# A change to a kernel

A Trainium2 kernel in raw Bass. Each change is traced through the code before it is run; then its result is given, and at the end why.

## The inputs

From the reference program:

~~~python
D_MODEL = 1024
BATCH = 1
SEQ = 1024
DEPTH = 1
N_MLA_HEADS = 4
MLA_NOPE_DIM = 64
MLA_ROPE_DIM = 32
MLA_QK_DIM = MLA_NOPE_DIM + MLA_ROPE_DIM
MLA_V_DIM = 64
MLA_Q_RANK = 384
MLA_KV_RANK = 256
MLA_WIDTH = N_MLA_HEADS * MLA_V_DIM
N_FOX_HEADS = 4
FOX_HEAD_DIM = 64
FOX_WIDTH = N_FOX_HEADS * FOX_HEAD_DIM
FOX_FORGET_BIAS_INIT = 3.0
S5_GROUPS = 16
S5_GROUP_CH = 16
S5_STATE = 64
S5_WIDTH = S5_GROUPS * S5_GROUP_CH
N_BRANCHES = 3
BRANCH_WIDTH = 256
D_FF = 2816
CONV_WIDTH = 3
Q_BLOCK = 128
ROPE_THETA = 10000.0
NORM_EPS = 1e-6
NEG_INF = -1e30
IN_WIDTHS = (MLA_Q_RANK, MLA_KV_RANK, MLA_ROPE_DIM,
             FOX_WIDTH, FOX_WIDTH, FOX_WIDTH, N_FOX_HEADS,
             S5_WIDTH, N_BRANCHES * D_MODEL)
D_IN = sum(IN_WIDTHS)
kernel_name = "hybrid_mla_fox_s5_gated_trunk"
~~~

The reference program's inputs, by name, type and shape:

~~~text
x: float32 [1, 1024, 1024]
positions: int32 [1, 1024]
attn_norm_g: float32 [1, 1024]
w_in: float32 [1, 1024, 4772]
q_lat_norm_g: float32 [1, 384]
w_uq: float32 [1, 384, 4, 96]
kv_lat_norm_g: float32 [1, 256]
w_ukv: float32 [1, 256, 4, 128]
mla_q_norm_g: float32 [1, 96]
mla_k_norm_g: float32 [1, 96]
fox_q_norm_g: float32 [1, 64]
fox_k_norm_g: float32 [1, 64]
fox_f_bias: float32 [1, 4]
s5_lambda_re: float32 [1, 16, 64]
s5_lambda_im: float32 [1, 16, 64]
s5_b_re: float32 [1, 16, 64, 16]
s5_b_im: float32 [1, 16, 64, 16]
s5_c_re: float32 [1, 16, 16, 64]
s5_c_im: float32 [1, 16, 16, 64]
s5_d: float32 [1, 16, 16]
s5_log_step: float32 [1, 16]
s5_w_glu: float32 [1, 256, 256]
s5_b_glu: float32 [1, 256]
w_branch: float32 [1, 3, 256, 1024]
w_out: float32 [1, 1024, 1024]
ffn_norm_g: float32 [1, 1024]
w_up: float32 [1, 1024, 5632]
ffn_conv_w: float32 [1, 3, 5632]
w_down: float32 [1, 2816, 1024]
~~~

## The kernel

This version passes the check below. Parts that the changes do not touch are left out, as marked.

~~~python
from contextlib import ExitStack
import math
import numpy as np
import concourse.bass as bass
from concourse import mybir
F32 = mybir.dt.float32
F32R = mybir.dt.float32r
BF16 = mybir.dt.bfloat16
I32 = mybir.dt.int32
ALU = mybir.AluOpType
ACT = mybir.ActivationFunctionType
AX = mybir.AxisListType
P = 128
T, D, KD = 1024, 1024, 8
TT = T // P
BANK = 512
# ... lines 17 to 20 left out
FH, FD = 4, 64
GR, GC, ST = 16, 16, 64
# ... lines 23 to 27 left out
KR = FD + 2 * FH + 2
# ... lines 29 to 61 left out
def setup(nc, ctx, ins):
# ... lines 63 to 76 left out
    m.R = m.sb("split_arena", [P, RW], F32R)
# ... lines 78 to 82 left out
    def split_in_f(name, off, n):
        return nc.alloc_sbuf_tensor_at(name, [P, n], F32R, offset=f_at + 4 * off)[:]
    m.plain_in_r, m.split_in_f = plain_in_r, split_in_f
    m.bf16_in_r = lambda name, off, n: nc.alloc_sbuf_tensor_at(name, [P, n], BF16, offset=r_at + 4 * off)[:]
    m.ident = m.sb("ident", [P, P])
# ... lines 88 to 98 left out
    m.ps = ctx.enter_context(nc.psum_tensor("ps", [P, 8, BANK], F32))
# ... lines 100 to 105 left out
    m.scr_act = nc.dram_tensor("scr_act", (FF // P, P, T), F32, kind="Internal").ap()
    m.scr_lat = nc.dram_tensor("scr_lat", (P, TT * 672), F32, kind="Internal").ap()
    return m
def f32(ap):
    return ap.bitcast(F32)
class NormAndTurn:
    def __init__(self, m, tag, gain, squares_to, scaled_to):
        self.m, self.gain, self.squares_to, self.scaled_to = m, gain, squares_to, scaled_to
        self.rows = cols(m.F, 0, TT, D)
# ... lines 115 to 146 left out
    def turn(self, pe, fills):
        for n in fills:
            half, k = divmod(n, KD)
            if k == 0:
                pe.wait_ge(self.scaled, 4 * half + 4)
            if n >= 4:
                pe.wait_ge(self.done, n - 3)
            for j in range(4):
                t = self.m.nc.tensor.transpose(self.m.ps[:, n % 4, j * P:(j + 1) * P],
                                               self.scaled_to[:, 4 * half + j, k * P:(k + 1) * P], self.m.ident[:])
            t.then_inc(self.turned, 1)
# ... lines 158 to 170 left out
def stage_load_norm_project(m):
# ... lines 172 to 272 left out
        at = 0
# ... lines 274 to 302 left out
        at = slice(t * ndim, (t + 1) * ndim)
# ... lines 304 to 356 left out
        for half in range(2):
# ... lines 358 to 408 left out
    def scalar(act):
# ... lines 410 to 412 left out
        at = 44
# ... lines 414 to 417 left out
        def split(c, half):
            if c == 0:
                act.wait_ge(raw_in[1], 16)
                src = raw[1]
            else:
                act.wait_ge(raw_in[half], (32, 80)[half])
                act.wait_ge(pair_mm, mm_of(5))
                src = quarter[half]
# ... lines 426 to 485 left out
        def pair():
# ... lines 487 to 531 left out
    def vector(dve):
        step = m.dve_step.on(dve)
        V = nc.vector
# ... lines 535 to 576 left out
        def split(c, half):
            dve.wait_ge(w_hi_done, FIRST_SPLITS if c == 0 else b_split(6) + 1 + half)
            src = raw[1] if c == 0 else quarter[half]
# ... lines 580 to 589 left out
        def first_sum():
            dve.wait_ge(nrm.done, 2 * KD)
            for cut, to in ((slice(0, 2), spare), (slice(2, 4), s_sum[1][:, 2:4])):
                step(V.tensor_tensor(to, a11[0][:, cut], a21[0][:, cut], ALU.subtract))
                step(V.tensor_tensor(to, to, a11[1][:, cut], ALU.add))
                ins = V.tensor_tensor(to, to, a21[1][:, cut], ALU.subtract)
# ... lines 596 to 636 left out
        def pair():
            low, high, whole = slice(0, 2), slice(2, 4), slice(0, 4)
# ... lines 639 to 750 left out
class GateFill:
# ... lines 752 to 756 left out
        at = 2 * KD * T
# ... lines 758 to 761 left out
        self.w_in, self.hi, self.lo, self.half_mm, self.out, self.stored = (
            m.lasting_sem(f"gate_{n}") for n in ("w_in", "hi", "lo", "mm", "out", "stored"))
        self.at = {"pe": 0, "act": 0}
# ... lines 765 to 785 left out
    def tensor(self, pe, n):
        m, nc = self.m, self.m.nc
        for i in range(self.at["pe"], self.at["pe"] + n):
# ... lines 789 to 797 left out
            src = (m.h_hi, m.h_lo, m.h_hi)[which]
# ... lines 799 to 857 left out
    hi = slice(VD * (h % 2), VD * (h % 2) + VD)
    lo = slice(VD - VD * (h % 2), 2 * VD - VD * (h % 2))
    return vv[h][:, :, hi], vv[h][:, :, lo]
class Attention:
# ... lines 862 to 880 left out
        self.at = {f: n for n, f in enumerate(fills)}
# ... lines 882 to 904 left out
    def turn(self, pe, f):
        nc, m, x = self.m.nc, self.m, self.fills[f]
        if f >= 2:
            pe.wait_ge(self.lo, f - 1)
        bank = m.ps[:, 4 + f % 2, :]
        if x[0] == "p":
            _, s, a, n = x
            for j in range(n):
                tr = nc.tensor.transpose(bank[:, j * P:(j + 1) * P], self.p_buf[s % 2][:, (a + j) * P:(a + j + 1) * P], m.ident[:])
        else:
            what, h, half = x
            if h == 0:
                self.ready(pe, what, half)
            elif self.rows_ready:
                self.rows_ready(pe, what, h)
            src = self.q_of if what == "q" else self.k_of
            for j in range(4):
                tr = nc.tensor.transpose(bank[0:self.kd, j * P:(j + 1) * P], src(h, 4 * half + j), m.ident[:])
        tr.then_inc(self.turned, 1)
# ... lines 924 to 948 left out
        first, second = self.kept_at(2 * p), self.kept_at(2 * p + 1)
# ... lines 950 to 998 left out
        what, h, half = x
        to = self.q_t if what == "q" else self.k_t
# ... lines 1001 to 1011 left out
        (hi, _), src = self.place(f)
        gain = self.gain["qk".index(x[0])] if self.gain and x[0] in "qk" else 1.0
        self.m.nc.scalar.activation(hi, src, ACT.Copy, scale=gain).then_inc(self.hi, 1)
# ... lines 1015 to 1025 left out
        h, half = divmod(g, 2)
# ... lines 1027 to 1030 left out
        h, half, main, other = self.out_rows(g)
# ... lines 1032 to 1036 left out
        h, half, _, _ = self.out_rows(g)
# ... lines 1038 to 1087 left out
        V = self.m.nc.vector
# ... lines 1089 to 1093 left out
        (hi, lo), src = self.place(f)
# ... lines 1095 to 1102 left out
        h, half, main, _ = self.out_rows(g)
# ... lines 1104 to 1107 left out
        h, half, _, _ = self.out_rows(g)
# ... lines 1109 to 1147 left out
class PairedScores(Attention):
# ... lines 1149 to 1154 left out
    def turn(self, pe, f):
        nc, m, x = self.m.nc, self.m, self.fills[f]
        if f >= 2:
            pe.wait_ge(self.lo, f - 1)
        bank = m.ps[:, 4 + f % 2, :]
        if x[0] == "p":
            _, s, a, n = x
            for j in range(n):
                tr = nc.tensor.transpose(bank[:, j * P:(j + 1) * P], self.p_buf[s % 2][:, (a + j) * P:(a + j + 1) * P], m.ident[:])
        else:
            what, h, half = x
            if h == 0:
                self.ready(pe, what, half)
            rows, first = (KR, 0) if what == "q" else (FD, FH)
            for j in range(4):
                tr = nc.tensor.transpose(bank[0:rows, j * P:(j + 1) * P], m.aug[:, 4 * half + j, first + h, 0:rows], m.ident[:])
        tr.then_inc(self.turned, 1)
# ... lines 1172 to 1181 left out
        keys, at = (i + 1) * P, slice(i * P, (i + 1) * P)
# ... lines 1183 to 1191 left out
    def place(self, f):
# ... lines 1193 to 1195 left out
        cut, bank = slice(x[2] * BANK, (x[2] + 1) * BANK), self.m.ps[:, 4 + f % 2, :]
# ... lines 1197 to 1209 left out
        (hi, _), src = self.place(f)
        gain = self.gain_of(f, KR if x[0] == "q" else FD)
        self.m.nc.scalar.activation(hi, src, ACT.Copy, scale=gain).then_inc(self.hi, 1)
# ... lines 1213 to 1222 left out
        (hi, lo), src = self.place(f)
# ... lines 1224 to 1230 left out
def stage_fox(m):
# ... lines 1232 to 1296 left out
    def tensor(pe):
        pe.wait_ge(m.fox_bias, 2)
        pe.wait_ge(m.fox_aug_ready, 1)
        for t in range(TT):
            tr = nc.tensor.transpose(m.ps[0:KR - FD, 1 + t // 4, t % 4 * P:(t % 4 + 1) * P], aug[:, t, FH, FD:KR], m.ident[:])
        tr.then_inc(bias_turned, 1)
# ... lines 1303 to 1314 left out
    V = nc.vector
# ... lines 1316 to 1318 left out
        step(V.scalar_tensor_tensor(out=ang, in0=turns, scalar=-part, in1=ang, op0=ALU.mult, op1=ALU.add))
    step(V.tensor_scalar(ang, ang, PI32, -PI32, ALU.min, ALU.max))
    step(V.scalar_tensor_tensor(out=absang, in0=ang, scalar=-1.0, in1=ang, op0=ALU.mult, op1=ALU.min))
    return V.tensor_scalar(absang, absang, math.pi / 2, None, ALU.add)
def stage_mla(m, proj, fox, fox_att):
# ... lines 1324 to 1336 left out
    kept = m.plain_in_r("mla_rope", W0 + 6 * T, 512)
# ... lines 1338 to 1358 left out
    pos_t_done, q_sq, k_sq, sq_read, rows, late_rows, tables_moved = (m.sem(f"mla_{n}") for n in (
# ... lines 1360 to 1367 left out
    def rows_ready(pe, what, h):
        if h == 1:
            pe.wait_ge(rows, 1 + "qk".index(what))
        else:
            pe.wait_ge(late_rows, 2 * (h - 2) + 1 + "qk".index(what))
    def scale(which, h, half, V=nc.vector, step=m.dve_step):
# ... lines 1374 to 1383 left out
    def rope(which, h, tiles, sn, cs, tmp, V=nc.vector, step=m.dve_step):
# ... lines 1385 to 1396 left out
    def later_head(pool, h):
        pool.wait_ge(tables_moved, 2)
        for which in (1, 0):
            scale(which, h, None, nc.gpsimd, m.pool_step)
            rope(which, h, slice(0, TT), *moved[0:2], moved[2:4], nc.gpsimd, m.pool_step).then_inc(late_rows, 1)
            pool.wait_ge(late_rows, 2 * (h - 2) + 2 - which)
    def later(dve, s, first):
# ... lines 1404 to 1408 left out
        for h, which, turned in LATER[s]:
            if turned:
                rope(which, h, slice(0, TT), kept_rope[:, 0], kept_rope[:, 1], [kept_tmp[:, i] for i in range(2)]).then_inc(rows, 1)
# ... lines 1412 to 1418 left out
    J = GR // 2
# ... lines 1420 to 1423 left out
    m.s5_rows_in, m.s5_c_in, m.s5_b_in = (m.lasting_sem(f"s5_{n}_in") for n in ("rows", "c", "b"))
# ... lines 1425 to 1545 left out
    def tensor(pe):
# ... lines 1547 to 1550 left out
        nc.tensor.transpose(m.ps[:, 5, 0:TT], pos8[0:TT, :], m.ident[0:TT, 0:TT]).then_inc(pos_t_done, 1)
        pe.wait_ge(fill.out, 2 * FOX_UNITS + 1)
        pe.wait_ge(fox_att.o_sum, 2 * FH)
        for f in range(10):
# ... lines 1555 to 1560 left out
            for j in range(4):
                tr = nc.tensor.transpose(m.ps[:, f % 4, j * P:(j + 1) * P], lat[:, 4 * half + j, r * P:(r + 1) * P], m.ident[:])
            tr.then_inc(filled, 1)
# ... lines 1564 to 1593 left out
        V = nc.vector
# ... lines 1595 to 1668 left out
def s5(m, past, mla_att):
    nc = m.nc
    J = GR // 2
# ... lines 1672 to 1692 left out
    at = [16640]
# ... lines 1694 to 1702 left out
    rows = m.s5_rows + [cols(m.F, 14848, P)[0:J]]
# ... lines 1704 to 1712 left out
    ps = m.ps
# ... lines 1714 to 1718 left out
        first = 8 * (bank % 2) + bank // 2
# ... lines 1720 to 1770 left out
    def scalar(act):
        A = nc.scalar.activation
# ... lines 1773 to 1775 left out
        A(stp, stp, ACT.Exp).then_inc(s["exp1"], 1)
# ... lines 1777 to 1780 left out
        A(e9, a9, ACT.Exp).then_inc(s["sc9"], 1)
        A(l_im, p9, ACT.Sin).then_inc(s["sc9"], 1)
        A(l_re, t9, ACT.Sin).then_inc(s["sc9"], 1)
        for n in range(4):
            f, e = divmod(n, 2)
            act.wait_ge(s["u_ps"], 2 * f + 2)
            A(u_t[:, 8 * f:8 * f + 8, HALF_ROWS[e]], ps[:, 2 + 2 * e + f, :].rearrange("p (g c) -> p g c", c=ST), ACT.Copy).then_inc(s["u_cp"], 1)
        fill.scalar(act, S5_FIRST_HALVES * HALF_UNIT - UNIT // 2 - HALF_UNIT)
        fill.copy_made(act)
        for n in range(4):
            i, e = divmod(n, 2)
            act.wait_ge(s["w_ps"], 2 * i + 2)
            A(w_t[i][:, :, HALF_ROWS[e]], ps[:, 4 + i + 2 * e, :].rearrange("p (j c) -> p j c", c=ST), ACT.Copy).then_inc(s["w_cp"], 1)
        act.wait_ge(s["tab_a"], 1)
        A(tab[1], tab[1], ACT.Sin).then_inc(s["tab_s"], 1)
        A(tab[0], tab[0], ACT.Sin).then_inc(s["tab_s"], 1)
        fill.scalar(act, S5_SECOND - S5_LAST)
        fill.copy_made(act)
        for n, f in enumerate(BANK_ORDER):
            act.wait_ge(s["y_ps"], 2 * (n // 2 + 1))
            dst = y[:, :, groups_of(f), :].rearrange("p s g h -> p g s h")
            A(dst, ps[:, 4 + f, :].rearrange("p (g s h) -> p g s h", g=4, s=CH), ACT.Gelu_apprx_tanh).then_inc(s["y_cp"], 1)
        fill.scalar(act, S5_LAST)
        fill.copy_made(act)
    def glu_scalar(act):
        A = nc.scalar.activation
        for f in range(5):
            if f < 4:
# ... lines 1809 to 1811 left out
                A(sg[f % 2], ps[:, 4 + f, :], ACT.Sigmoid, bias=m.b_glu[:, f // 2:f // 2 + 1]).then_inc(s["g_sg"], 1)
            if f:
                mt, half = divmod(f - 1, 2)
                act.wait_ge(s["g_y"], f)
                A(m.br_hi[:, 4 + mt, half * BANK:(half + 1) * BANK], y_out(f - 1), ACT.Copy).then_inc(s["g_hi"], 1)
    def tensor(pe, between):
        I = m.ident
# ... lines 1819 to 1822 left out
        for i in range(3):
            tr = nc.tensor.transpose(ps[:, 7, i * J:(i + 1) * J], rows[i], I[0:J, 0:J])
        tr.then_inc(s["row_t"], 1)
# ... lines 1826 to 1830 left out
        for g in range(GR):
            for e, r in enumerate(HALF_ROWS):
                tr = nc.tensor.transpose(ps[:, 2 + 2 * e + g // 8, g % 8 * ST:(g % 8 + 1) * ST], u[r, g].rearrange("p s h -> p (s h)"), I[r, r])
                if g % 8 == 7:
                    tr.then_inc(s["u_ps"], 1)
# ... lines 1836 to 1838 left out
        for n in range(2 * J):
            i, j = divmod(n, J)
            for e, r in enumerate(HALF_ROWS):
                tr = nc.tensor.transpose(ps[:, 4 + i + 2 * e, j * ST:(j + 1) * ST], w[i][r, j].rearrange("p s h -> p (s h)"), I[r, r])
                if j == J - 1:
                    tr.then_inc(s["w_ps"], 1)
# ... lines 1845 to 1847 left out
        for j in range(J):
            for i, mat in enumerate((m_re, m_im)):
                for g2, r in enumerate(HALF_ROWS):
                    bank, cut = bank_of(2 * j + g2)
# ... lines 1852 to 1866 left out
        for g in range(GR):
            bank, cut = bank_of(g)
            nc.tensor.matmul(ps[:, 4 + bank, cut], u_t[:, g, :], toep[:, g, :], start=(cut.start == 0), stop=False, skip_group_check=True)
        pe.wait_ge(s["s_rdy"], 1)
        for j in range(J):
            for i, mat in enumerate((m_re, m_im)):
                for g2, r in enumerate(HALF_ROWS):
                    bank, cut = bank_of(2 * j + g2)
# ... lines 1875 to 1880 left out
        for mt in range(2):
            for st in range(CH):
                for e, r in enumerate(HALF_ROWS):
                    tr = nc.tensor.transpose(ps[:, 4 + 2 * mt + e, st * ST:(st + 1) * ST], y[r, st, 8 * mt:8 * mt + 8, :].rearrange("p g h -> p (g h)"), I[r, r])
                    if st == CH - 1:
                        tr.then_inc(s["yt_ps"], 1)
# ... lines 1887 to 1896 left out
    def vector(dve):
        step = m.dve_step.on(dve)
        V = nc.vector
        TTo, TS, STT = V.tensor_tensor, V.tensor_scalar, V.scalar_tensor_tensor
        dve.wait_ge(m.s5_rows_in, 48)
        V.tensor_copy(rows[2].rearrange("j (g p) -> j g p", g=2),
# ... lines 1903 to 1968 left out
        step(V.tensor_reduce(mask16, m.ident[:].rearrange("p (a h) -> p h a", h=GC), AX.X, ALU.add))
# ... lines 1970 to 1975 left out
        for n, f in enumerate(BANK_ORDER):
            dve.wait_ge(s["k_ps"], 2 * (n // 2 + 1))
            o = kk[:, groups_of(f), :]
            src = ps[:, f, :].rearrange("p (g n) -> p g n", g=4)
            step(V.tensor_copy(o[:, :, GC:], src[:, :, GC:]))
            TTo(o[:, :, 0:GC], src[:, :, 0:GC], dmat[:, groups_of(f), :], ALU.add).then_inc(s["k_cp"], 1)
# ... lines 1982 to 2014 left out
        for f in range(4):
            mt, half = divmod(f, 2)
# ... lines 2017 to 2020 left out
        for f in range(5):
            if f < 4:
                dve.wait_ge(s["g_sg"], f + 1)
                cut = slice(f % 2 * BANK, (f % 2 + 1) * BANK)
                TTo(y_out(f), y_t[:, f // 2].rearrange("p c s -> p (c s)")[:, cut], sg[f % 2], ALU.mult).then_inc(s["g_y"], 1)
            if f:
                mt, half = divmod(f - 1, 2)
                cut = slice(half * BANK, (half + 1) * BANK)
# ... lines 2029 to 2035 left out
class UpProjection:
# ... lines 2037 to 2039 left out
    HK = KD // 2
    PAIRS = FF // P
    def __init__(self, m):
        self.m = m
        HK, HT = self.HK, BANK
        blk = lambda b: m.R[:, b * T:b * T + HT]
        late = lambda b: m.R[:, b * T + HT:(b + 1) * T]
        self.w = {j: tuple(blk(2 * (j - 1) + i).rearrange("p (k f) -> p k f", f=P) for i in range(2)) for j in range(1, 8)}
        self.s = [m.plain_in_r(f"up_s{b}", b * T, HT).rearrange("p (k f) -> p k f", f=P) for b in (14, 15)]
# ... lines 2049 to 2054 stand in the diff
        self.conv = [cols(m.F, (2 + i) * T, T) for i in range(2)]
        self.gated = [cols(m.F, (4 + i) * T, T) for i in range(2)]
        self.w_in = [m.sem(f"up_in{i}") for i in range(2)]
        self.hi = {j: m.sem(f"up_w{j}_hi") for j in range(1, 8)}
        self.lo = {j: m.sem(f"up_w{j}_lo") for j in range(1, 8)}
# ... lines 2060 to 2066 left out
        self.src = m.ins["w_up"][0].rearrange("(h k p) n -> p h k n", p=P, h=2)
        self.mids = 0
    def bank(self, name, i):
        return self.m.ps[:, self.BANK_OF[name][i % 2], :]
    def load(self, sp, i):
        for g in range(2):
            at = g * FF + i * P
            sp.dma_start(self.raw[i % 2][:, g], self.src[:, :, :, at:at + P]).then_inc(self.w_in[i % 2], 16)
# ... lines 2075 to 2088 left out
    def copy_p1(self, act, i):
# ... lines 2090 to 2092 left out
        self.m.nc.scalar.activation(self.p1, self.bank("a", i), ACT.Copy).then_inc(self.p1_out, 1)
    def copy_u2(self, act, i):
# ... lines 2095 to 2097 left out
        self.m.nc.scalar.activation(self.u2, self.bank("a", i), ACT.Copy).then_inc(self.u2_out, 1)
    def copy_p7(self, act, i):
# ... lines 2100 to 2102 left out
        self.m.nc.scalar.activation(self.p7, self.bank("c", i), ACT.Copy).then_inc(self.p7_out, 1)
    def copy_u4(self, act, i):
# ... lines 2105 to 2107 left out
        self.m.nc.scalar.activation(self.u4, self.bank("a", i), ACT.Copy).then_inc(self.u4_out, 1)
    def copy_c12(self, act, i):
# ... lines 2110 to 2112 left out
        self.m.nc.scalar.activation(self.up[0][:, BANK:], self.bank("a", i), ACT.Copy).then_inc(self.c12, 1)
    def tap(self, j, g, i):
        at = 44 * j + g * self.PAIRS + i
# ... lines 2116 to 2133 left out
        V, raw = self.m.nc.vector, self.raw[i % 2]
# ... lines 2135 to 2138 left out
        V.scalar_tensor_tensor(out=self.s[0], in0=raw[:, 1, 0], scalar=-1.0, in1=raw[:, 1, 1], op0=ALU.mult, op1=ALU.subtract).then_inc(self.s_done[1], 1)
        dve.wait_ge(self.s_done[1], i + 1)
        V.scalar_tensor_tensor(out=self.s[1], in0=self.s[0], scalar=-1.0, in1=raw[:, 0, 0], op0=ALU.mult, op1=ALU.subtract).then_inc(self.s_done[2], 1)
    def weight_sums_second(self, dve, i):
        V, raw = self.m.nc.vector, self.raw[i % 2]
# ... lines 2144 to 2149 left out
    def add_c11(self, dve, i):
# ... lines 2151 to 2154 left out
        self.m.nc.vector.tensor_tensor(self.up[0][:, 0:BANK], self.bank("b", i), self.p1, ALU.add).then_inc(self.c11, 1)
    def add_c21(self, dve, i):
        dve.wait_ge(self.mm[4], i + 1)
        dve.wait_ge(self.u2_out, i + 1)
        self.m.nc.vector.tensor_tensor(self.up[1][:, 0:BANK], self.bank("c", i), self.u2, ALU.add).then_inc(self.c21, 1)
# ... lines 2160 to 2166 left out
        up, c = self.up[g], self.conv[g]
        V = self.m.nc.vector
        dve.wait_ge((self.scaled_g, self.scaled_v)[g], i + 1)
        V.scalar_tensor_tensor(out=c[:, 1:], in0=up[:, 0:T - 1], scalar=self.tap(1, g, i), in1=c[:, 1:], op0=ALU.mult, op1=ALU.add).then_inc(self.mid, 1)
        self.mids += 1
        dve.wait_ge(self.mid, self.mids)
        V.scalar_tensor_tensor(out=c[:, 2:], in0=up[:, 0:T - 2], scalar=self.tap(0, g, i), in1=c[:, 2:], op0=ALU.mult,
                               op1=ALU.add).then_inc((self.conv_g, self.conv_v)[g], 1)
# ... lines 2175 to 2180 left out
    def product(self, pe, j, i, parts=range(HK)):
# ... lines 2182 to 2188 left out
        o = self.bank(self.SUMS[j], i)
# ... lines 2190 to 2195 left out
class DownProjection:
# ... lines 2197 to 2206 left out
        self.m, self.up = m, up
# ... lines 2208 to 2211 left out
        self.at = {"a21": 0, "b12": H, "b22": 2 * H, "a11": 3 * H, "b11": 4 * H, "a22": 5 * H}
# ... lines 2213 to 2217 left out
        self.hi, self.lo, self.mm, self.summed, self.copied, self.added, self.last, self.saved = (
            m.sem(f"down_{n}") for n in ("hi", "lo", "mm", "summed", "copied", "added", "last", "saved"))
# ... lines 2220 to 2224 left out
        for what, first, per, count in (("s3", 19, 2, C), ("t3", 20, 2, C), ("t2", 28, 2, C), ("s2", 29, 2, C), ("t4", 41, 1, HF),
                                        ("s1", 50, 2, C), ("t1", 51, 2, C), ("s4", 63, 1, HF)):
# ... lines 2227 to 2234 left out
    def pair(self, n):
        j, k = self.ORDER[n // self.HF], n % self.HF
        at = {x: y + k * BANK for x, y in self.at.items()}
# ... lines 2238 to 2254 left out
    def load_slot(self, sp, j, k):
# ... lines 2256 to 2259 left out
        to = self.all[:, self.slot(j, k):self.slot(j, k) + BANK]
# ... lines 2261 to 2264 left out
        src = self.m.scr_act[f][:, 0:BANK] if features else self.m.ins["w_down"][0, f * P:(f + 1) * P, 0:BANK]
        sp.dma_start(to, src).then_inc(self.slot_in[self.slot_number(j, k)], 16)
# ... lines 2267 to 2272 left out
        to = [self.chunk(name, c)[:, 0:n * BANK].rearrange("p (f n) -> p f n", n=BANK) for name in ("a21", "b12")]
        sp.dma_start(to[0], self.m.scr_act[f:f + n, :, 0:BANK].rearrange("f p t -> p f t")).then_inc(self.wide_in[c][0], 16)
        sp.dma_start(to[1], self.m.ins["w_down"][0, f * P:(f + n) * P, 0:BANK].rearrange("(f p) n -> p f n", p=P)).then_inc(self.wide_in[c][0], 16)
    def load_chunk(self, sp, name, c):
        half, other = int(name[1 if name[0] == "b" else 2]) - 1, int(name[2 if name[0] == "b" else 1]) - 1
        f, n = half * self.HF + 2 * c, min(2, self.HF - 2 * c)
        cut = slice(other * BANK, (other + 1) * BANK)
        if name[0] == "a":
            src = self.m.scr_act[f:f + n, :, cut].rearrange("f p t -> p f t")
        else:
            src = self.m.ins["w_down"][0, f * P:(f + n) * P, cut].rearrange("(f p) n -> p f n", p=P)
        sp.dma_start(self.chunk(name, c).rearrange("p (f n) -> p f n", n=BANK), src).then_inc(self.res_in[c], 16)
# ... lines 2285 to 2305 left out
        to = self.m.ins["out"][0, r * BANK:(r + 1) * BANK, c * BANK:(c + 1) * BANK].rearrange("(t p) n -> p t n", p=P)
# ... lines 2307 to 2310 left out
    def split_hi(self, act, n):
# ... lines 2312 to 2327 left out
        self.m.nc.scalar.activation(self.hi_of[n % 3], self.pair(n)[0], ACT.Copy).then_inc(self.hi, 1)
# ... lines 2329 to 2339 left out
    def split_lo(self, dve, n):
        dve.wait_ge(self.hi, n + 1)
        self.m.nc.vector.tensor_tensor(self.lo_of[n % 3], self.pair(n)[0], f32(self.hi_of[n % 3]), ALU.subtract).then_inc(self.lo, 1)
    def sum(self, dve, what, c):
        V, Q = self.m.nc.vector, self.chunk
        last = min(2 * c + 1, self.HF - 1)
        if what == "s3":
            dve.wait_ge(self.res_in[c], 16 + 80)
            dve.wait_ge(self.lo, self.step_of(1, last) + 1)
            ins = V.tensor_tensor(Q("a11", c), Q("a11", c), Q("a21", c), ALU.subtract)
        elif what == "t3":
            dve.wait_ge(self.res_in[c], 16 + 80)
            ins = V.tensor_tensor(Q("b12", c), Q("b22", c), Q("b12", c), ALU.subtract)
        elif what == "t2":
            dve.wait_ge(self.summed, self.made["t3", c])
            dve.wait_ge(self.lo, self.step_of(1, last) + 1)
            ins = V.tensor_tensor(Q("b11", c), Q("b12", c), Q("b11", c), ALU.add)
        elif what == "s2":
            dve.wait_ge(self.res_in[c], 16 + 96)
            dve.wait_ge(self.lo, self.step_of(7, last) + 1)
            ins = V.tensor_tensor(Q("a11", c), Q("a22", c), Q("a11", c), ALU.subtract)
        elif what == "s1":
            dve.wait_ge(self.summed, self.made["s3", c])
            ins = V.tensor_tensor(Q("a21", c), Q("a21", c), Q("a22", c), ALU.add)
        elif what == "t1":
            dve.wait_ge(self.summed, self.made["t4", last])
            dve.wait_ge(self.lo, self.step_of(6, last) + 1)
            ins = V.tensor_tensor(Q("b11", c), Q("b22", c), Q("b11", c), ALU.subtract)
        else:
            j, name = {"t4": (4, "b11"), "s4": (3, "a11")}[what]
            dve.wait_ge(self.slot_in[self.slot_number(j, c)], self.slot_full(j, c))
            dve.wait_ge(self.summed, self.made["t2" if what == "t4" else "s2", c // 2])
            slot = self.all[:, self.slot(j, c):self.slot(j, c) + BANK]
            other = self.at[name] + c * BANK
            ins = V.tensor_tensor(slot, slot, self.all[:, other:other + BANK], ALU.subtract)
# ... lines 2375 to 2415 left out
    def step(self, pe, n):
# ... lines 2417 to 2431 left out
        i = self.pair(n)[1]
        (a_hi, b_hi), (a_lo, b_lo) = ((h[n % 3][:, i, :], h[n % 3][:, 1 - i, :]) for h in (self.hi_of, self.lo_of))
        for t in range(4):
            cut = slice(t * P, (t + 1) * P)
# ... lines 2436 to 2443 left out
def stage_s5_combine_out_ffn(m, mla, mla_att):
    nc, ps = m.nc, m.ps
# ... lines 2446 to 2450 left out
    rows = cols(m.F, 0, TT, D)
# ... lines 2452 to 2460 left out
    wo_hi = [cols(m.R, A1 + 2 * k * D if k < 2 else A0 + 2 * (k - 2) * D, D) for k in range(KD)]
    wo_lo = [cols(m.R, (A1 + 2 * k * D if k < 2 else A0 + 2 * (k - 2) * D) + D, D) for k in range(KD)]
    w_at = ((KD - 1) * T, (KD - 1) * T + 4 * P, (2 * KD - 1) * T)
    w_hi = [cols(m.R, at, 2, P) for at in w_at]
    w_lo = [cols(m.R, at + 2 * P, 2, P) for at in w_at]
# ... lines 2466 to 2504 left out
    def project(pe, it, u):
        n = u % NB
        hi, lo = w_hi[u % DEEP], w_lo[u % DEEP]
        after(pe, lo_done, it * UNITS + u + 1)
        after(pe, mul_done, it * UNITS + u - (DEEP - 1))
        for k in range(2):
            for w, src in ((hi, m.br_hi), (hi, m.br_lo), (lo, m.br_hi)):
                for half in range(2):
                    cut = slice(half * BANK, (half + 1) * BANK)
                    mm = nc.tensor.matmul(proj_ps[u % DEEP][:, cut], w[:, k, :], src[:, 2 * n + k, cut], start=(k == 0 and w is hi and src is m.br_hi),
# ... lines 2515 to 2527 left out
    up = UpProjection(m)
    row_trips = [m.sem(f"row_trips{t}") for t in range(TT)]
    down = DownProjection(m, up, row_trips)
    HK = UpProjection.HK
# ... lines 2532 to 2534 left out
    sq_done, ms_done, rstd_done, scaled, ffn_turned, ffn_hi, ffn_lo, gain_in, k0_mm = (
        m.sem(f"ffnn_{n}") for n in ("sq", "ms", "rstd", "scaled", "turned", "hi", "lo", "gain_in", "k0_mm"))
    row_sum = {j: m.sem(f"ffnn_t{j}") for j in (2, 3)}
    kept, t1_made, t4_made = (m.sem(f"ffnn_{n}") for n in ("kept", "t1_made", "t4_made"))
    gain_row = [m.F[:, 14848:14848 + D].rearrange("p (k f) -> p k f", f=P),
                m.plain_in_r("ffnn_gain", 0, KD * T).rearrange("p (k t) -> p k t", t=T)[:, :, 4 * P:5 * P]]
    left, right = slice(0, BANK), slice(BANK, D)
    t3_row = cols(m.F, 16896, 4, BANK)
    b22_row, t2_row = rows[:, 4:8, right], rows[:, 0:4, left]
    TURNS = ((3, b22_row), (7, t3_row), (6, t2_row))
    SUM_OF = {7: 3, 6: 2}
    turned_as = {j: n for n, (j, _) in enumerate(TURNS)}
# ... lines 2547 to 2552 stand in the diff
        @block.sync
        def _(sp):
            mla.sync(sp)
            branch.sync(sp, lambda sp: [load_raw(sp, 0, u) for u in range(READY)])
# ... lines 2557 to 2578 left out
            sp.dma_start(rows, m.ins["x"][0].rearrange("(i p) d -> p i d", p=P)).then_inc(x_in, 16)
# ... lines 2580 to 2583 left out
            for t in range(TT):
# ... lines 2585 to 2588 left out
                sp.dma_start(m.scr_x[t * P:(t + 1) * P, :], rows[:, t, :]).then_inc(row_trips[t], 16)
# ... lines 2590 to 2592 left out
            sp.wait_ge(ffn_turned, KD + 4 * (turned_as[7] + 1))
# ... lines 2594 to 2641 left out
        def _(act):
# ... lines 2643 to 2650 left out
            A = nc.scalar.activation
            def merged_hi(d, u):
                after(act, sum_done, d + 1)
                A(m.R[:, bass.ds(d * T, T)], total[u // NB % 2], ACT.Copy).then_inc(mg_hi, 1)
            def out_split(k):
                act.wait_ge(wo_in[slot[k]], 16 * (1 + sum(slot[j] == slot[k] for j in range(k))))
                A(wo_hi[k], wo_raw[slot[k]], ACT.Copy).then_inc(wo_hi_done, 1)
# ... lines 2658 to 2675 left out
                out_split(k)
            def square(t):
                act.wait_ge(x_add, 2 * t + 2)
                if t == 0:
# ... lines 2680 to 2711 stand in the diff
            act.wait_ge(out_mm, TT)
            for j in (1, 2, 5, 6, 4):
                up.split_hi(act, j, 0)
            square(4)
            for k in range(HK):
                first_half_hi(k)
            square(5)
            for k in range(HK, KD):
                first_half_hi(k)
# ... lines 2721 to 2723 left out
            for k in range(HK):
                keep_b21(k)
# ... lines 2726 to 2728 left out
            for k in range(HK):
                keep_b22(k)
# ... lines 2731 to 2733 left out
            for k in range(HK):
                keep_t2(k)
            t1_high(0)
            up.copy_p7(act, 0)
            for k in range(1, HK):
                t1_high(k)
# ... lines 2740 to 2789 left out
        def _(dve):
# ... lines 2791 to 2799 left out
            def merged_lo(d, u):
                after(dve, mg_hi, d + 1)
                V.tensor_tensor(m.R[:, bass.ds(d * T + KD * T, T)], total[u // NB % 2], f32(m.R[:, bass.ds(d * T, T)]),
# ... lines 2803 to 2826 left out
            def residual(n):
                t, half = divmod(n, 2)
                dve.wait_ge(out_mm, n + 1)
                r = rows[:, t, half * BANK:(half + 1) * BANK]
# ... lines 2831 to 2834 left out
            def scale(t):
# ... lines 2836 to 2839 left out
                r = rows[:, t, :].rearrange("p (k f) -> p k f", f=P)
                V.scalar_tensor_tensor(out=r, in0=r, scalar=rstd[:, t:t + 1], in1=gain_row[t // 4], op0=ALU.mult, op1=ALU.mult).then_inc(scaled, 1)
            def row_sums(t):
                dve.wait_ge(scaled, t + 5)
                if t == 0:
                    dve.wait_ge(ffn_turned, KD)
                    dve.wait_ge(up.lo[4], 1)
                b11, b12, b22 = rows[:, t, left], rows[:, t + 4, left], rows[:, t + 4, right]
                V.tensor_tensor(t3_row[:, t, :], b22, b12, ALU.subtract).then_inc(row_sum[3], 1)
# ... lines 2849 to 2867 stand in the diff
                V.tensor_tensor(lo, b21_t[k], f32(hi), ALU.subtract).then_inc(ffn_lo, 1)
            def b22_low(k):
# ... lines 2870 to 2879 stand in the diff
                mean(t)
            for t in range(4):
                scale(t)
            residual(8), residual(9)
# ... lines 2884 to 2892 left out
            for k in range(HK):
                first_half_lo(k)
# ... lines 2895 to 2897 left out
            for k in range(HK, KD):
                first_half_lo(k)
# ... lines 2900 to 2919 left out
            for k in range(HK - 1):
                make_t1(k)
            t1_low(0)
            make_t1(HK - 1)
            for k in range(1, HK):
                t1_low(k)
# ... lines 2926 to 2983 left out
        def _(pool):
# ... lines 2985 to 2995 left out
            body(ITERS - 1, last=True)
            m.pool_step.on(pool)
            m.pool_step(nc.gpsimd.memset(expo, -0.5))
            for t in range(TT):
# ... lines 3000 to 3007 stand in the diff
            mla.tensor(pe)
            branch.tensor(pe, lambda pe: project(pe, 0, 0))
            project(pe, 0, 1)
            pe.wait_ge(s5_done["g_lo"], 4)
# ... lines 3012 to 3016 left out
            def out_product(n, k):
                t, half = divmod(n, 2)
                o, cut = ps[:, OUT_BANK[n], :], slice(half * BANK, (half + 1) * BANK)
                hi, lo = (a[:, k, t * P:(t + 1) * P] for a in (m.h_hi, m.h_lo))
                nc.tensor.matmul(o, hi, wo_hi[k][:, cut], start=(k == 0), stop=False)
                nc.tensor.matmul(o, hi, wo_lo[k][:, cut], start=False, stop=False)
                mm = nc.tensor.matmul(o, lo, wo_hi[k][:, cut], start=False, stop=(k == KD - 1))
                if k == KD - 1:
# ... lines 3025 to 3057 stand in the diff
            for k in range(KD):
                pe.wait_ge(mg_lo, k + 1)
                pe.wait_ge(wo_lo_done, k + 1)
                for n in (6, 7, 0, 1, 2, 3, 4, 5) if k == 0 else range(8):
                    if k == 0 and n in (0, 2, 4):
                        pe.wait_ge(mul_done, ALL - 2 + n // 2)
                    out_product(n, k)
            for n in range(8, 2 * TT):
                pe.wait_ge(x_add, n - 7 if n < 12 else n - 3)
# ... lines 3067 to 3075 stand in the diff
            up.product(pe, 2, 0)
            turn_rows(3)
            up.product(pe, 1, 1, range(2))
            turn_rows(7)
            up.product(pe, 1, 1, range(2, HK))
# ... lines 3081 to 3083 left out
            pe.wait_ge(ffn_lo, KD + HK * split_as[5] + 1)
# ... lines 3085 to 3121 left out
~~~

## The check

Each version is built for the chip and then run in the instruction-level simulator with its race detector on. The run must end, and the outputs must be finite and agree with the reference within bounds. A version can fail by a data race, a semaphore race, a deadlock, NaN or inf, wrong values, a read of memory that it has not written, or a refusal by the build. The simulator fills memory that was never written with NaN and refuses most reads of bytes that still belong to an earlier tile. The race detector takes semaphore waits and drains, with what follows from them, as order. Queue order serves between TensorE's matmuls and transposes, except in the row-tile case below; on another engine it does not order a compute instruction's write after an earlier compute instruction's read, whatever the distance. It also counts as data races, when nothing orders them, two engines on one PSUM bank and 32-partition quadrant, reads included; two matmuls from different row tiles of one tiling mode into one bank and quadrant; and two Pool instructions in which different Q7 cores both read or both write the same 16 partitions, the cores being counted from each operand's start partition. A wait on an engine's compute instruction covers its earlier compute instructions. Most reads of SBUF or PSUM bytes last written under another tensor's name are refused, padding included.

## Change 1, to the kernel above

~~~diff
--- before.py
+++ after.py
@@ -2049,6 +2049,11 @@
         own = lambda arena, at: [tuple(arena[:, at + i * T + e * HT:at + i * T + (e + 1) * HT] for e in range(2)) for i in range(HK)]
         self.h = {1: own(m.split_in_f("up_b11", 8192, 4 * T), 0), 2: own(m.split_in_f("up_b21", 12288, 4 * T), 0), 6: own(m.R, 16384), 7: own(m.R, 20480), 4: own(m.R, 24576),
                   3: [(late(i), late(4 + i)) for i in range(HK)], 5: [(late(8 + i), late(12 + i)) for i in range(HK)]}
+        halves = lambda arena, at, first: [arena[:, at + 2 * p * T:at + (2 * p + 2) * T].rearrange("p (a t) -> p a t", t=T)[:, :, first:first + HT].rearrange(
+            "p a (j q) -> p a j q", q=P)[:, :, :, 64 * e:64 * e + 64] for p in range(HK // 2) for e in range(2)]
+        whole = lambda arena, at: (halves(arena, at, 0), halves(arena, at, HT))
+        self.h_halves = {1: whole(m.split_in_f("up_b11_halves", 8192, 4 * T), 0), 2: whole(m.split_in_f("up_b21_halves", 12288, 4 * T), 0),
+                         6: whole(m.R, 16384), 7: whole(m.R, 20480), 5: (halves(m.R, 8 * T, HT), halves(m.R, 12 * T, HT))}
         self.raw = [cols(m.F, 16896, 2, 2, HK, P), cols(m.plain_in_r("up_raw1", 28672, 2 * T), 0, 2, 2, HK, P)]
         self.p1, self.u2, self.p7, self.u4 = (m.plain_in_r(f"up_part{i}", 30720 + i * HT, HT) for i in range(4))
         self.up = [cols(m.F, i * T, T) for i in range(2)]
@@ -2547,6 +2552,12 @@
     split_as = {7: 0, 6: 1, 5: 2, 4: 3, 3: 4}
     kept_as = {"b21": 0, "b22": 1, "t2": 2}
     t2_t, b21_t, b22_t = ([rows[:, 4 * i:4 * i + 4, at + k * P:at + (k + 1) * P] for k in range(HK)] for i, at in ((0, 0), (0, BANK), (1, BANK)))
+    b21_halves, b22_halves, t2_halves = ([rows[:, 4 * i:4 * i + 4, at + 2 * p * P:at + (2 * p + 2) * P].rearrange("p t (a q) -> p a t q", a=2)[:, :, :, 64 * e:64 * e + 64]
+                                          for p in range(HK // 2) for e in range(2)] for i, at in ((0, BANK), (1, BANK), (0, 0)))
+    def half_bank(n):
+        return ps[:, 4 + n % 4, :].rearrange("p (a t q) -> p a t q", a=2, t=4)
+    def both(n):
+        return n // 2 * 2 + 2
     def by_tile(ap):
         return ap.rearrange("p (t q) -> p t q", q=P)
     with nc.Block() as block:
@@ -2680,32 +2691,31 @@
                     act.wait_ge(wo_lo_done, KD)
                 A(junk, rows[:, t, :], ACT.Square, accum_out=ssq[:, t:t + 1]).then_inc(sq_done, 1)
                 act.wait_ge(sq_done, t + 1)
-            def first_half_hi(k):
-                act.wait_ge(ffn_turned, k + 1)
-                A(up.h[1 + k // HK][k % HK][0], ps[:, 4 + k % 4, :], ACT.Copy).then_inc(ffn_hi, 1)
+            def first_half_hi(n):
+                act.wait_ge(ffn_turned, both(n))
+                A(up.h_halves[1 + n // HK][0][n % HK], half_bank(n), ACT.Copy).then_inc(ffn_hi, 1)
             def turned_hi(j):
-                for k in range(HK):
-                    f = HK * turned_as[j] + k
-                    act.wait_ge(ffn_turned, KD + f + 1)
-                    A(up.h[j][k][0], ps[:, 4 + k, :], ACT.Copy).then_inc(ffn_hi, 1)
-            def keep_b21(k):
-                act.wait_ge(ffn_lo, HK + k + 1)
-                A(b21_t[k], by_tile(ps[:, 4 + k, :]), ACT.Copy).then_inc(kept, 1)
-            def keep_b22(k):
+                for n in range(HK):
+                    act.wait_ge(ffn_turned, KD + HK * turned_as[j] + both(n))
+                    A(up.h_halves[j][0][n], half_bank(n), ACT.Copy).then_inc(ffn_hi, 1)
+            def keep_b21(n):
+                act.wait_ge(ffn_lo, HK + n + 1)
+                A(b21_halves[n], half_bank(n), ACT.Copy).then_inc(kept, 1)
+            def keep_b22(n):
                 act.wait_ge(row_sum[3], 4)
-                act.wait_ge(ffn_turned, KD + HK * turned_as[3] + k + 1)
-                A(b22_t[k], by_tile(ps[:, 4 + k, :]), ACT.Copy).then_inc(kept, 1)
-            def keep_t2(k):
-                act.wait_ge(ffn_lo, KD + HK * split_as[6] + k + 1)
-                A(t2_t[k], by_tile(ps[:, 4 + k, :]), ACT.Copy).then_inc(kept, 1)
-            def t1_high(k):
-                act.wait_ge(t1_made, k + 1)
-                A(up.h[5][k][0], ps[:, 4 + k, :], ACT.Copy).then_inc(ffn_hi, 1)
+                act.wait_ge(ffn_turned, KD + HK * turned_as[3] + both(n))
+                A(b22_halves[n], half_bank(n), ACT.Copy).then_inc(kept, 1)
+            def keep_t2(n):
+                act.wait_ge(ffn_lo, KD + HK * split_as[6] + n + 1)
+                A(t2_halves[n], half_bank(n), ACT.Copy).then_inc(kept, 1)
+            def t1_high(n):
+                act.wait_ge(t1_made, n + 1)
+                A(up.h_halves[5][0][n], half_bank(n), ACT.Copy).then_inc(ffn_hi, 1)
             def t4_high(k):
                 act.wait_ge(t4_made, k + 1)
                 A(by_tile(up.h[4][k][0]), b21_t[k], ACT.Copy).then_inc(ffn_hi, 1)
             def b22_high(k):
-                act.wait_ge(kept, HK * kept_as["b22"] + k + 1)
+                act.wait_ge(kept, HK * kept_as["b22"] + both(k))
                 A(by_tile(up.h[3][k][0]), b22_t[k], ACT.Copy).then_inc(ffn_hi, 1)
             for t in range(4):
                 square(t)
@@ -2849,19 +2859,18 @@
                 dve.wait_ge(row_sum[3], t + 1)
                 V.tensor_tensor(b11, t3_row[:, t, :], b11, ALU.add).then_inc(row_sum[2], 1)
             def turned_lo(j):
-                for k in range(HK):
-                    hi, lo = up.h[j][k]
-                    dve.wait_ge(ffn_hi, KD + HK * split_as[j] + k + 1)
-                    V.tensor_tensor(lo, ps[:, 4 + k, :], f32(hi), ALU.subtract).then_inc(ffn_lo, 1)
-            def make_t1(k):
-                dve.wait_ge(kept, HK * kept_as["t2"] + k + 1)
-                dve.wait_ge(kept, HK * kept_as["b22"] + k + 1)
-                bank = by_tile(ps[:, 4 + k, :])
-                V.tensor_tensor(bank, bank, b22_t[k], ALU.subtract).then_inc(t1_made, 1)
-            def t1_low(k):
-                hi, lo = up.h[5][k]
-                dve.wait_ge(ffn_hi, KD + HK * split_as[5] + k + 1)
-                V.tensor_tensor(lo, ps[:, 4 + k, :], f32(hi), ALU.subtract).then_inc(ffn_lo, 1)
+                for n in range(HK):
+                    hi, lo = (a[n] for a in up.h_halves[j])
+                    dve.wait_ge(ffn_hi, KD + HK * split_as[j] + n + 1)
+                    V.tensor_tensor(lo, half_bank(n), f32(hi), ALU.subtract).then_inc(ffn_lo, 1)
+            def make_t1(n):
+                dve.wait_ge(kept, HK * kept_as["t2"] + n + 1)
+                dve.wait_ge(kept, HK * kept_as["b22"] + n + 1)
+                V.tensor_tensor(half_bank(n), half_bank(n), b22_halves[n], ALU.subtract).then_inc(t1_made, 1)
+            def t1_low(n):
+                hi, lo = (a[n] for a in up.h_halves[5])
+                dve.wait_ge(ffn_hi, KD + HK * split_as[5] + n + 1)
+                V.tensor_tensor(lo, half_bank(n), f32(hi), ALU.subtract).then_inc(ffn_lo, 1)
             def t4_low(k):
                 hi, lo = (by_tile(a) for a in up.h[4][k])
                 dve.wait_ge(ffn_hi, KD + HK * split_as[4] + k + 1)
@@ -2870,10 +2879,10 @@
                 hi, lo = (by_tile(a) for a in up.h[3][k])
                 dve.wait_ge(ffn_hi, KD + HK * split_as[3] + k + 1)
                 V.tensor_tensor(lo, b22_t[k], f32(hi), ALU.subtract).then_inc(ffn_lo, 1)
-            def first_half_lo(k):
-                hi, lo = up.h[1 + k // HK][k % HK]
-                dve.wait_ge(ffn_hi, k + 1)
-                V.tensor_tensor(lo, ps[:, 4 + k % 4, :], f32(hi), ALU.subtract).then_inc(ffn_lo, 1)
+            def first_half_lo(n):
+                hi, lo = (a[n % HK] for a in up.h_halves[1 + n // HK])
+                dve.wait_ge(ffn_hi, n + 1)
+                V.tensor_tensor(lo, half_bank(n), f32(hi), ALU.subtract).then_inc(ffn_lo, 1)
             for n in range(8):
                 residual(n)
             for t in range(4):
@@ -3000,8 +3009,8 @@
                 pool.wait_ge(ms_done, t + 1)
                 nc.gpsimd.tensor_tensor(rstd[:, t:t + 1], ssq[:, t:t + 1], expo[:, t:t + 1], ALU.pow).then_inc(rstd_done, 1)
             for k in range(HK):
-                pool.wait_ge(kept, HK * kept_as["b21"] + k + 1)
-                pool.wait_ge(kept, HK * kept_as["t2"] + k + 1)
+                pool.wait_ge(kept, HK * kept_as["b21"] + both(k))
+                pool.wait_ge(kept, HK * kept_as["t2"] + both(k))
                 nc.gpsimd.tensor_tensor(b21_t[k], b21_t[k], t2_t[k], ALU.subtract).then_inc(t4_made, 1)
         @block.tensor
         def _(pe):
@@ -3025,33 +3034,36 @@
                     mm.then_inc(out_mm, 1)
                 elif k == 0 and n == 2 * TT - 1:
                     mm.then_inc(k0_mm, 1)
-            def turn(k, half, bank):
-                for j in range(4):
-                    tr = nc.tensor.transpose(ps[:, bank, j * P:(j + 1) * P], rows[:, 4 * half + j, k * P:(k + 1) * P], m.ident[:])
-                return tr
-            def turn_first_half(ks):
+            def turn_pair(pair, src):
+                for i in range(8):
+                    a, t = divmod(i, 4)
+                    k = 2 * pair + a
+                    for e in range(2):
+                        r, bank = slice(64 * e, 64 * e + 64), 4 + 2 * (pair % 2) + e
+                        tr = nc.tensor.transpose(ps[:, bank, 64 * i:64 * i + 64], src[r, t, k * P:(k + 1) * P], m.ident[r, r])
+                        if i == 7:
+                            tr.then_inc(ffn_turned, 1)
+            def turn_first_half(pairs):
                 pe.wait_ge(scaled, 4)
                 pe.wait_ge(x_add, 8)
-                for k in ks:
-                    if k >= 4:
-                        pe.wait_ge(ffn_lo, k - 3)
-                    turn(k, 0, 4 + k % 4).then_inc(ffn_turned, 1)
+                for pair in pairs:
+                    if pair >= 2:
+                        pe.wait_ge(ffn_lo, 2 * pair - 2)
+                    turn_pair(pair, rows[:, 0:4, :])
             def turn_rows(j):
                 n, src = turned_as[j], TURNS[turned_as[j]][1]
                 if j == 3:
                     pe.wait_ge(scaled, TT)
                 else:
                     pe.wait_ge(row_sum[SUM_OF[j]], 4)
-                for k in range(HK):
+                for pair in range(HK // 2):
                     if j == 3:
-                        pe.wait_ge(kept, HK * kept_as["b21"] + k + 1)
+                        pe.wait_ge(kept, HK * kept_as["b21"] + 2 * pair + 2)
                     if j == 7:
-                        pe.wait_ge(kept, HK * kept_as["b22"] + k + 1)
+                        pe.wait_ge(kept, HK * kept_as["b22"] + 2 * pair + 2)
                     if j == 6:
-                        pe.wait_ge(ffn_lo, KD + HK * split_as[7] + k + 1)
-                    for t in range(4):
-                        tr = nc.tensor.transpose(ps[:, 4 + k, t * P:(t + 1) * P], src[:, t, k * P:(k + 1) * P], m.ident[:])
-                    tr.then_inc(ffn_turned, 1)
+                        pe.wait_ge(ffn_lo, KD + HK * split_as[7] + 2 * pair + 2)
+                    turn_pair(pair, src)
             def first_product(j):
                 pe.wait_ge(ffn_lo, KD + HK * (split_as[j] + 1))
                 up.product(pe, j, 0)
@@ -3067,9 +3079,9 @@
                 for k in range(KD):
                     out_product(n, k)
                 if n == 10:
-                    turn_first_half(range(HK))
+                    turn_first_half(range(HK // 2))
                 if n == 11:
-                    turn_first_half(range(HK, KD))
+                    turn_first_half(range(HK // 2, HK))
             pe.wait_ge(ffn_lo, KD)
             pe.wait_ge(x_add, 14)
             up.product(pe, 1, 0)
~~~

### Trace

1. Hunks in order.
- `UpProjection`: adds `h_halves`, with two new tensors `up_b11_halves` and `up_b21_halves` at the F offsets of `up_b11` and `up_b21`; entries 5, 6, 7 are views of `m.R`.
- Adds `b21_halves`, `b22_halves`, `t2_halves` (views of `rows`), `half_bank(n)` (bank 4+n%4) and `both(n)`.
- ScalarE copies: new views; waits on `ffn_turned` and `kept` use `both`.
- VectorE `turned_lo`, `make_t1`, `t1_low`: new views, same counts.
- VectorE `first_half_lo`: new views.
- Pool: waits on `kept` use `both(k)`.
- TensorE: `turn_pair` issues 64-row transposes into two banks; waits per pair.
- `turn_first_half` is called with pairs 0-1 and 2-3.

2. Are the transposes legal and laid out as read? Input `src[r, t, k*P:(k+1)*P]` is [64,128], identity `m.ident[r, r]` is [64,64], output `ps[:, bank, 64*i:64*i+64]` is [128,64] fp32. Input and identity start at the same partition, 0 or 64, which meets the Trainium skill, "TensorE: Matmul & The Clock Gate": the tile row follows the operands' start partition. Eight outputs fill 512 columns, one bank. Column 64*(4a+t)+q holds feature block 2*pair+a, token t*128+64e+q, which is `half_bank`'s "(a t q)".

3. Do two row tiles share a bank? Pair 0: e=0 to bank 4, e=1 to bank 5; pair 1: banks 6, 7; pair 2: banks 4, 5 again. Even banks take only row tile 0, odd banks only row tile 64, so row tiles never meet.

4. Do the views match? `halves` entry index is 2p+e; element [a,j,q] lies at (2p+a)*T+first+128j+64e+q. `own` puts chunk i at i*T (hi) and i*T+HT (lo), so i=2p+a agrees. Entry 5: `late(8+i)` is at (8+i)*T+HT, as `halves(m.R, 8*T, HT)` gives; lo from 12*T likewise. First half n=5: pair 2, e=1, bank 5, blocks 4 and 5, stored in `h_halves[2][0][1]` (p=0, e=1), chunks 0 and 1 of h[2]. `b21_halves[n]` is [p,a,t,q] with the same meaning. Each view has three free dims on dim-0 partitions. Geometry agrees.

5. `ffn_turned` counts. Two increments per pair: first half 8 = `KD`, each `turn_rows` 4 = `HK`. `both` gives 2,2,4,4,6,6,8,8. The two increments come from different row tiles, but every printed wait is for an even value, covering both banks. The sync wait `KD + 4 * (turned_as[7] + 1)` = 16 is even too. No wait can be met by either increment alone.

6. Bank reuse. Pair 2 waits `ffn_lo` ≥ 2: `first_half_lo(0)`, `(1)` read banks 4, 5, each after its ScalarE copy through `ffn_hi`. Pair 3 waits 4, for banks 6, 7. `turn_rows(3)` pair 0 waits `kept` ≥ 2, pair 1 ≥ 4; `keep_b21(n)` follows `ffn_lo` ≥ 5+n, so ScalarE and VectorE alternate on the bank. `turn_rows(7)` waits `kept` 6, 8. `turn_rows(6)` waits `ffn_lo` 10, 12. Every reader is covered.

7. Do wider `keep_*` writes overrun unread rows? `keep_b21(0)` writes `rows[:,0:4]` right blocks 0, 1, the sources of pair 2; it follows `ffn_lo` 5, `ffn_hi` 5, `ffn_turned` 6, so pair 2 is complete. `keep_b22(0)` waits `ffn_turned` 10, the pair that read blocks 0, 1 of `b22_row`, and `row_sum[3]` 4. `keep_t2(0)` follows `ffn_lo` 13, `ffn_hi` 13, `ffn_turned` 18, pair 0 of `t2_row`. Ordered by those chains.

8. Readers of kept data. `make_t1(1)` reads `b22_halves[1]`, written by `keep_b22(1)` (`kept` 6), and waits 6 and 10. Pool k=0 reads whole blocks, needing both halves, and waits `kept` 2 and 10; k=3 waits 4 and 12. `b22_high(0)` waits 6. `b22_low(k)` follows through `ffn_hi`. All sufficient.

9. Deadlock? `turn_first_half` pair 2 needs two `first_half_lo`, which need `ffn_hi` 1, 2, which need `ffn_turned` 2 from pair 0, issued at n=10. The old code waited up to `ffn_lo` 4 at the same place, and the largest wait of each group is unchanged. No cycle appears in the printed lines.

10. Partial waits of consumers. `pe.wait_ge(ffn_lo, KD + HK * split_as[5] + 1)` waits for 17, the first `t1_low`. Previously this completed chunk 0 of h[5]; now it completes half the tokens of chunks 0 and 1, so a product on chunk 0 would need 18. The statements after this wait are left out, so it remains an open risk, later in time than step 11.

11. Who writes the bytes under each name? `self.h[1]` is built on `m.split_in_f("up_b11", 8192, 4 * T)`; `h_halves[1]` on `m.split_in_f("up_b11_halves", 8192, 4 * T)`. `split_in_f` calls `alloc_sbuf_tensor_at(name, ...)`, so these are two tensors over the same bytes. Before the change `first_half_hi` and `first_half_lo` wrote `up.h[1]` and `up.h[2]`. Now both write only `h_halves`. Their own read `f32(hi)` is under the new name and is consistent. The diff leaves `product` untouched, and h[1], h[2] have no printed reader other than the products, so `up.product(pe, 1, 0)`, after `ffn_lo` ≥ `KD`, takes its operand from the old `self.h[1]`. The body of `product` is mostly left out, but the passing code could only have reached these bytes through `self.h`, since `h_halves` did not exist. Nothing in the new code writes `up_b11`. The bytes were last written as `up_b11_halves`, and the check refuses most reads of bytes last written under another tensor's name. The same holds for `up.product(pe, 2, 0)` and `up_b21`. Entries 5, 6, 7 stay under `m.R` and escape this.

12. Space. The new tensors overlay existing offsets in the F arena and add no bytes; placing named tensors over an arena at a fixed offset is what `split_in_f` exists for, so no refusal follows from the printed lines.

13. Weighing. Layout, bank use and semaphore counts close. The name mismatch of step 11 occurs on every schedule at the first matmul of `up.product(pe, 1, 0)`, which TensorE issues before the wait of step 10. The possible race of step 10 would come only afterwards. The forecast is a refused read of `up_b11` bytes belonging to `up_b11_halves`.

Verdict before the run: it reads memory that it has not written, or goes out of bounds (chance of passing: 7 in 100).

### Result

The version read memory that it had not written, or went out of bounds.

~~~text
RuntimeError: Attempt to read data for sbuf tensor up_b11_70 (id: 38) accessed memory that's potentially conflicting with
  - up_b11_halves_72 (line 84, 
~~~

## Trying a fix

Step 11 found it: `up_b11_70` (id 38) is the tensor behind `h[1]`, and `up_b11_halves_72`, allocated at line 84, wrote its bytes; the message is cut there. Both views need one tensor, likewise for `up_b21`. Step 10's wait must count `t1_low(1)`, 18, likely for chunk 0.

~~~diff
--- before.py
+++ after.py
@@ -2048,10 +2048,11 @@
         self.s = [m.plain_in_r(f"up_s{b}", b * T, HT).rearrange("p (k f) -> p k f", f=P) for b in (14, 15)]
         own = lambda arena, at: [tuple(arena[:, at + i * T + e * HT:at + i * T + (e + 1) * HT] for e in range(2)) for i in range(HK)]
-        self.h = {1: own(m.split_in_f("up_b11", 8192, 4 * T), 0), 2: own(m.split_in_f("up_b21", 12288, 4 * T), 0), 6: own(m.R, 16384), 7: own(m.R, 20480), 4: own(m.R, 24576),
+        b11, b21 = m.split_in_f("up_b11", 8192, 4 * T), m.split_in_f("up_b21", 12288, 4 * T)
+        self.h = {1: own(b11, 0), 2: own(b21, 0), 6: own(m.R, 16384), 7: own(m.R, 20480), 4: own(m.R, 24576),
                   3: [(late(i), late(4 + i)) for i in range(HK)], 5: [(late(8 + i), late(12 + i)) for i in range(HK)]}
         halves = lambda arena, at, first: [arena[:, at + 2 * p * T:at + (2 * p + 2) * T].rearrange("p (a t) -> p a t", t=T)[:, :, first:first + HT].rearrange(
             "p a (j q) -> p a j q", q=P)[:, :, :, 64 * e:64 * e + 64] for p in range(HK // 2) for e in range(2)]
         whole = lambda arena, at: (halves(arena, at, 0), halves(arena, at, HT))
-        self.h_halves = {1: whole(m.split_in_f("up_b11_halves", 8192, 4 * T), 0), 2: whole(m.split_in_f("up_b21_halves", 12288, 4 * T), 0),
+        self.h_halves = {1: whole(b11, 0), 2: whole(b21, 0),
                          6: whole(m.R, 16384), 7: whole(m.R, 20480), 5: (halves(m.R, 8 * T, HT), halves(m.R, 12 * T, HT))}
         self.raw = [cols(m.F, 16896, 2, 2, HK, P), cols(m.plain_in_r("up_raw1", 28672, 2 * T), 0, 2, 2, HK, P)]
@@ -2744,7 +2745,8 @@
             for k in range(HK):
                 keep_t2(k)
-            t1_high(0)
+            for k in range(2):
+                t1_high(k)
             up.copy_p7(act, 0)
-            for k in range(1, HK):
+            for k in range(2, HK):
                 t1_high(k)
             up.copy_u2(act, 0)
@@ -3094,5 +3096,5 @@
             first_product(7)
             first_product(6)
-            pe.wait_ge(ffn_lo, KD + HK * split_as[5] + 1)
+            pe.wait_ge(ffn_lo, KD + HK * split_as[5] + 2)
             up.product(pe, 2, 1)
             first_product(5)
~~~

`h` and `h_halves` now view the same two tensors, so the writes and the product reads share a name. Waiting for 18 covers both halves of the first chunk pair of `h[5]`. It could deadlock if product 7 came later, so `t1_high(1)` moves before `copy_p7`; it needs only `make_t1(1)`, already needed before `t1_low(0)`. The main risk left is another per-chunk wait for `h[5]` in the left-out TensorE lines. Chance of passing: 80 in 100.

The patched version passed the check.

The run confirms the shared allocation, in the simulator and not on a chip. That hunk moves no address, so a chip would get the same accesses. The wait for 18 and the moved `t1_high(1)` were not tested alone. "Step 10's wait must count `t1_low(1)`" is false as a must: it guesses at left-out lines, and no message shows a race there. The fix's diff prints what follows that wait: `up.product(pe, 2, 1)` and then `first_product(5)`, which itself waits for `ffn_lo` at 8 + 4·3 = 20. So `first_product(5)` does not need the wait for 18, which only adds order there. The feared deadlock does not show either, since `first_product(7)` stands before the wait. The shared allocation only quiets the check.

## Why change 1 failed

The check ties written bytes to the tensor's name, and `split_in_f` makes a new tensor at each call, even at an equal offset.

Before the change `first_half_hi` and `first_half_lo` wrote through `up.h[1 + k // HK]`, so writer and reader shared a name. The reader is likely a matmul of `up.product(pe, 1, 0)`; its operand lines are left out.

By the code, only the checker objects. `pe.wait_ge(ffn_lo, KD)` orders all eight low writes, and through `ffn_hi` the high writes, before the product. Neither version was run on a chip.

The trace in hindsight. Step 11 decided it, and its reading of the two names holds. It inferred the reader from the left-out body of `product`. The message confirms the tensor that was read but names no instruction, so step 13's "first matmul" remains likely only.

Step 10's doubt, about the wait for `ffn_lo` at 8 + 4·2 + 1 = 17, rested on left-out lines and was never shown as a fault. For `first_product(5)` its own wait for 20 answers the doubt; what the wait for 17 guards for `up.product(pe, 2, 1)` is left out. The patched version waits for 18 there, so its pass cannot tell whether 17 was enough. The pass bears out the layout, bank and count checks of steps 2 to 9, in the simulator only.

To carry over. When a change adds a new view of an existing buffer through a fresh `alloc_sbuf_tensor_at` name over any of the same bytes, list every writer and reader of those bytes and check that each reader uses the name that last wrote them. Most reads by an untouched reader on the old name are refused once the writers move to the new one.
